# A change to a kernel

A Trainium2 kernel in raw Bass. Each change is traced through the code before it is run; then its result is given, and at the end why.

## The inputs

From the reference program:

~~~python
D_MODEL = 1024
BATCH = 1
SEQ = 512
DEPTH = 2
DEC_BATCH = 1
DEC_SEQ = 64
PAST_LEN = 1024
CHUNK = 64
HEAD_DIM = 64
A_HEADS = 4
A_WIDTH = A_HEADS * HEAD_DIM
A_BAND_CHUNKS = 8
A_WINDOW = A_BAND_CHUNKS * CHUNK
REL_MAX = 128
REL_SIZE = REL_MAX + CHUNK
B_HEADS = 8
B_WIDTH = B_HEADS * HEAD_DIM
Q_BLOCK = 128
C_GROUPS = 4
C_GROUP_W = 64
C_WIDTH = C_GROUPS * C_GROUP_W
C_CHUNK = 128
N_BRANCH = 3
P_TOTAL = 3 * A_WIDTH + 3 * B_WIDTH + B_HEADS + 2 * C_WIDTH + N_BRANCH * D_MODEL
D_FF = 2752
FFN_RES = 0.5
N_MOD = 9
RMS_EPS = 1e-6
NEG_INF = -1e30
FORGET_BIAS_INIT = 3.0
kernel_name = "hybrid_streaming_encoder_step"
_drawn_inputs = setup_inputs
def setup_inputs(seed: int = 0) -> dict:
    key = jax.random.key(seed)
    ks = jax.random.split(key, 26)
    def nrm(k, shape, s=1.0):
        return jax.random.normal(k, shape, jnp.float32) * s
    a_rows = min(A_WINDOW, PAST_LEN)
    return {
        "x_prompt": nrm(ks[0], (BATCH, SEQ, D_MODEL)),
        "x_sample": nrm(ks[1], (DEC_BATCH, DEC_SEQ, D_MODEL)),
        "c_prompt": nrm(ks[2], (BATCH, D_MODEL)),
        "c_sample": nrm(ks[3], (DEC_BATCH, D_MODEL)),
        "cache_a_k": nrm(ks[4], (DEPTH, DEC_BATCH, a_rows, A_HEADS, HEAD_DIM)),
        "cache_a_v": nrm(ks[5], (DEPTH, DEC_BATCH, a_rows, A_HEADS, HEAD_DIM)),
        "cache_b_k": nrm(ks[6], (DEPTH, DEC_BATCH, PAST_LEN, B_HEADS, HEAD_DIM)),
        "cache_b_v": nrm(ks[7], (DEPTH, DEC_BATCH, PAST_LEN, B_HEADS, HEAD_DIM)),
        "cache_b_logf": jax.nn.log_sigmoid(FORGET_BIAS_INIT + nrm(ks[8], (DEPTH, DEC_BATCH, PAST_LEN, B_HEADS))),
        "w_ada": nrm(ks[9], (DEPTH, D_MODEL, N_MOD * D_MODEL), 0.5 * D_MODEL ** -0.5),
        "b_ada": nrm(ks[10], (DEPTH, N_MOD * D_MODEL), 0.02),
        "norm_g": 1.0 + nrm(ks[11], (DEPTH, 6, D_MODEL), 0.01),
        "ffn_w1": nrm(ks[12], (DEPTH, 2, D_MODEL, 2 * D_FF), D_MODEL ** -0.5),
        "ffn_w2": nrm(ks[13], (DEPTH, 2, D_FF, D_MODEL), D_FF ** -0.5),
        "w_in": nrm(ks[14], (DEPTH, D_MODEL, P_TOTAL), D_MODEL ** -0.5),
        "b_forget": FORGET_BIAS_INIT + nrm(ks[15], (DEPTH, B_HEADS), 0.1),
        "b_gate": nrm(ks[16], (DEPTH, N_BRANCH * D_MODEL), 0.02),
        "a_rel_bias": nrm(ks[17], (DEPTH, A_HEADS, REL_SIZE), 0.5),
        "c_vnorm_g": 1.0 + nrm(ks[18], (DEPTH, C_WIDTH), 0.01),
        "c_spatial_w": nrm(ks[19], (DEPTH, C_GROUPS, C_CHUNK, C_CHUNK), C_CHUNK ** -0.5),
        "c_spatial_b": 1.0 + nrm(ks[20], (DEPTH, C_GROUPS, C_CHUNK), 0.1),
        "w_br_a": nrm(ks[21], (DEPTH, A_WIDTH, D_MODEL), A_WIDTH ** -0.5),
        "w_br_b": nrm(ks[22], (DEPTH, B_WIDTH, D_MODEL), B_WIDTH ** -0.5),
        "w_br_c": nrm(ks[23], (DEPTH, C_WIDTH, D_MODEL), C_WIDTH ** -0.5),
        "w_out": nrm(ks[24], (DEPTH, D_MODEL, D_MODEL), D_MODEL ** -0.5),
    }
def setup_inputs(seed=0):
    import zlib
    import numpy as np
    out = dict(_drawn_inputs(seed))
    spreads = {}
    factors = {'cache_b_logf': 46.388,
     'norm_g': 5.156,
     'b_gate': 8.0,
     'a_rel_bias': 3.011,
     'c_vnorm_g': 22.884,
     'cache_b_v': 3.444,
     'b_forget': 4.128}
    for name, (base, spread) in spreads.items():
        noise = np.random.default_rng([zlib.crc32(name.encode()), seed]).standard_normal(out[name].shape)
        drawn = base * np.exp(spread * noise) if base else spread * noise
        out[name] = jnp.asarray(drawn.astype(out[name].dtype))
    for name, factor in factors.items():
        out[name] = (out[name] * factor).astype(out[name].dtype)
    return out
~~~

## The kernel

This version passes the check below. Parts that the changes do not touch are left out, as marked.

~~~python
import itertools
import numpy as np
import concourse.bass as bass
from concourse import mybir
F32 = mybir.dt.float32
F32R = mybir.dt.float32r
ACT = mybir.ActivationFunctionType
ALU = mybir.AluOpType
AXX = mybir.AxisListType.X
P = 128
D_MODEL = 1024
SEQ = 512
DEC = 64
TOK = SEQ + DEC
HALF = TOK // 2
# ... lines 16 to 18 left out
HD = 64
# ... lines 20 to 24 left out
KD = D_MODEL // P
KF = -(-D_FF // P)
N_MOD = 9
N_ADA = N_MOD * KD
NT = 5
# ... lines 30 to 32 left out
A_PAIRS, B_PAIRS = A_HEADS // 2, B_HEADS // 2
NP = A_PAIRS + B_PAIRS
UNITS = 10
TWINS = UNITS // 2
SEGS_A, SEGS_B = 10, 11
NSEG = B_PAIRS * SEGS_B + A_PAIRS * SEGS_A
PROBS = 3
# ... lines 40 to 42 left out
NCONST, NMASK = 2, 3
F_PROMPT, F_SAMPLE, F_CACHED = slice(0, 32), slice(32, 40), slice(64, 128)
# ... lines 45 to 52 stand in the diff
CHUNK_COLS = CHUNK_TILES * P
GATE_AT, GATE_COLS = 3, KD * P // 4
# ... lines 55 to 58 left out
CHUNKS = [("f1a", F1_CHUNKS), ("f2a", KF), ("tri", 3 * (NP + 1)), ("uc", 2), ("gate", 4 * KD), ("out", KD),
          ("f1b", F1_CHUNKS), ("f2b", KF)]
TRI_PAIRS = [0, 1, 2] + [(g + T + 1) % 2 for T in range(1, NP + 1) for g in range(3)]
# ... lines 62 to 73 left out
    half, units, at = 0, [], {}
    for stage, mods in ADA_STAGES:
        at[stage] = len(units)
        for part in (0, 1) if mods else ():
            half ^= part
            units += [(stage, half, m * KD + t) for m in mods for t in range(KD)]
    at[None] = len(units)
# ... lines 81 to 98 left out
    at, base = [0] * (len(counts[0]) - 1), {}
    for name, *n in counts:
        base[name] = tuple(at)
        at = [x + y for x, y in zip(at, n)]
# ... lines 103 to 115 left out
BOTH = (0, 1)
F2_PIECES = [(o, BOTH) for o in range(KD - 1)] + [(KD - 1, (0,)), (KD - 1, (1,))]
BANDS = 4
BAND = P // BANDS
# ... lines 120 to 126 left out
PIECES = (F2_PIECES, OUT_PIECES, F2_PIECES)
PIECE_AT = (0, len(F2_PIECES), len(F2_PIECES) + len(OUT_PIECES))
N_PIECES = sum(len(x) for x in PIECES)
# ... lines 130 to 133 left out
H_GROUPS = ((0, 1), (1, 2), (2, 4), (4, 6), (6, 8))
OUT_H = ((0, 4), (4, 6), (6, 8))
def pieces(j, b=None):
    want = BOTH if b is None else (b,)
    return [p for p, (_, halves) in enumerate(PIECES[j]) if halves == want]
def y_pair(j, o):
    if j != 1:
        return (o + 1) % 2, o // 2
    if o == KD - 3:
        return 2, 0
    return o % 2, o // 2 - (o == KD - 1)
def last_piece(j, b):
# ... lines 146 to 153 stand in the diff
def is_last(l, j):
    return l == DEPTH - 1 and j == 2
# ... lines 156 to 159 left out
        self.sem = nc.alloc_semaphore(name)
        self.per_layer, self.slots, self.step = per_layer, slots, step
    def done(self, l, n):
        return (l * self.per_layer + n + 1) * self.step + self.slots
# ... lines 164 to 171 left out
STAGE_ENDS = (35, 59, 83, 107, 130, (NP - 1) * TRI + 4 * KD)
HEAD_WORK = (1, 1, 2, 2, 1, 2, 1, 1)
WORK = HEAD_WORK + (0, 1, 2, 0) + (0, 2, 2, 0) * (TWINS - 2)
# ... lines 175 to 178 left out
    for at in (17, 21, 14, 5, 3, 2, 22, 18, 10, 7, 6):
# ... lines 180 to 184 left out
    done, end = STAGE_ENDS[st - 1] if st else LEAD, st * TRI + (part + 1) * KD
# ... lines 186 to 208 left out
assert len(SOFTMAXES) % PROBS == 0
def place(u):
    return SOFTMAXES.index(u) % PROBS
def last_user(u):
    n = SOFTMAXES.index(u) - PROBS
    v = SOFTMAXES[n] + (SOFTMAXES[n] == SU)
    return v if n >= 0 else v - UNITS
def build_program(nc, ins, outs):
    arena = [(nc.sbuf_base + 31) // 32 * 32]
    def sb(name, shape, dt=F32, at=None):
        n = int(np.prod(shape[1:])) * 4
        if at is None and n >= ALIGN * SLOTS:
            arena[0] = (arena[0] + ALIGN - 1) // ALIGN * ALIGN
        if at is None:
            at = arena[0]
            arena[0] += (n + 31) // 32 * 32
# ... lines 225 to 240 stand in the diff
    w_lo = sb("w_lo", [P, SLOTS, CHUNK_COLS], F32R)
    w_in = sb("w_raw", [P, SLOTS, CHUNK_COLS], at=w_at)
    ada_at = arena[0]
    c_half = sb("c_half", [P, 2, ADA_K])
    ada_w = sb("ada_w", [P, 2, ADA_K])
    mask = sb("mask", [P, NMASK, P], at=ada_at)
# ... lines 247 to 262 stand in the diff
    hid = sb("hid", [P, KF - 1, TOK], at=big + KF * TOK * 4)
    rms = sb("rms", [P, 3, TOK], at=big + 2 * TOK * 4)
    sq_h = sb("sq_h", [P, KD, TOK], at=big + 5 * TOK * 4)
    sq_in = sb("sq_in", [P, KD, XW], at=xl_at)
    start_bands = sb("start_bands", [P, TOK], at=big + 5 * TOK * 4)
    first_at = big + 7 * TOK * 4
# ... lines 269 to 272 left out
    ada_sum = sb("ada_sum", [P, 2, P], at=start_at + 256)
    c_rows = sb("c_rows", [2, D_MODEL], at=start_at + 256 + 2 * P * 4)
# ... lines 275 to 283 stand in the diff
    SC = PAST + DEC
    at = [att]
# ... lines 286 to 291 left out
    prob = sa("prob", [P, PROBS, SC])
# ... lines 293 to 299 left out
    v_tok_c = sb("v_tok_c", [P, NT, 256], at=sp_at)
    w_mix = sb("w_mix", [P, C_GROUPS, P], at=sp_at + NT * 1024)
    c_gain = sb("c_gain", [P, 256], at=sp_at + NT * 1024 + 2048)
# ... lines 303 to 308 left out
    v_tok = sa("v_tok", [P, NT, P])
# ... lines 310 to 314 left out
    logf = sa("logf", [P, NT, B_HEADS])
# ... lines 316 to 319 left out
    ps = nc.alloc_psum_tensor("ps", [P, 8, 512], F32)
    pair = [ps[:, 2 * p:2 * p + 2, 0:HALF] for p in range(4)]
    sum_y = [ps[:, bank, 0:HALF] for bank in (4, 7)]
    def shifted(p):
        return ps[:, 2 * p + 1, HALF:HALF + SH]
    ada_out = [ps[:, bank, 0:ADA_K] for bank in (5, 6)]
    start_ps = ps[:, 5:7, 0:HALF]
# ... lines 327 to 337 left out
    f_prompt = nc.dram_tensor("f_prompt", (DEPTH, B_HEADS, SEQ), F32, kind="Internal").ap()
    f_cached = nc.dram_tensor("f_cached", (DEPTH, B_HEADS, PAST), F32, kind="Internal").ap()
# ... lines 340 to 345 stand in the diff
    lo_ready = S("lo_ready", 0)
    chunk_done = S("chunk_done", 0)
# ... lines 348 to 362 left out
    prod_hi = S("prod_hi", 2 * KF + KD)
    prod_lo = S("prod_lo", 2 * KF + KD)
# ... lines 365 to 375 left out
    shift_high = S("shift_high", 3, 1)
    y_half = S("y_half", N_HALVES)
    sq_ready = S("sq_ready", N_PIECES)
    z_half = S("z_half", 3)
    y_added = S("y_added", N_PIECES, 2)
    sum_y_ready = S("sum_y_ready", 6)
    est_ready = S("est_ready", 6)
    y_norm_step = S("y_norm_step", 6 * 3)
    z_scaled = S("z_scaled", 6 * len(H_GROUPS))
# ... lines 385 to 441 left out
    o_high = S("o_high", NP * TWINS + 2)
    o_taken = S("o_taken", NP * TWINS + 2, 1)
# ... lines 444 to 453 left out
    def shifts(l, n):
        at = (l * N_MOD + 3 * n) * KD
        return ada_all[:, at:at + KD, :]
# ... lines 457 to 464 left out
    def _(sp):
# ... lines 466 to 496 left out
        def exchange_tail(l, f):
            sp.wait_ge(tail_made.sem, tail_made.done(l, f))
            sp.dma_start(tail_ug[0:TAIL, :], tail_gu[TAIL:P, :]).then_inc(tail_in.sem, 16)
            sp.dma_start(tail_ug[TAIL:P, :], tail_gu[0:TAIL, :]).then_inc(tail_in.sem, 16)
# ... lines 501 to 531 left out
        for b in BOTH:
            for k0, k1 in OUT_H:
                sp.wait_ge(h_ready.sem, h_ready.done(DEPTH - 1, h_index(2, b, k1 - 1)))
                sp.dma_start(outs["h"][:, k0:k1, columns(b)], h[:, k0:k1, columns(b)]).then_inc(out_h.sem, 16)
    @block.tensor
    def _(pe):
        credits(pe, [prob_turned, o_summed])
        mm, turn_in = nc.tensor.matmul, nc.tensor.transpose
        def split_tile(out, c, t, hi, lo, cols, first, last, halves=BOTH):
            s = c % SLOTS
            wh, wl = w_hi[:, s, t * P:(t + 1) * P], w_lo[:, s, t * P:(t + 1) * P]
            for n, (w, xx) in enumerate(((wh, hi), (wh, lo), (wl, hi))):
                for b in halves[::-1] if n == 1 else halves:
                    width = cols(b).stop - cols(b).start
                    r = mm(ps[:, 2 * out + b, 0:width], w, xx[:, cols(b)],
                           start=first and n == 0, stop=last and n == 2)
            return r
        def tail_tile(out, c, t, halves):
            s, k = c % SLOTS, KF - 1
            for w in (w_hi, w_lo):
                for b in halves:
                    r = mm(ps[:, 2 * out + b, 0:HALF], w[:, s, t * P:(t + 1) * P], hid_hi[:, k, columns(b)],
# ... lines 554 to 559 left out
        def whole_chunk(l, ph, i, p, group, hi, lo, cols, gate=None):
            c = chunk(l, ph, i)
            chunk_ready(c)
            pair_free(l, ph, p, group)
            for t in range(KD):
                if gate is not None:
                    gate(t)
                r = split_tile(p, c, t, hi[:, t, :], lo[:, t, :], cols, t == 0, t == KD - 1)
            r.then_inc(chunk_done.sem, 1)
        def x_half(l, ph, s, k, b):
# ... lines 570 to 582 stand in the diff
            for k in range(KD):
                n = k % BANDS
                r = mm(pair[3][n * BAND:(n + 1) * BAND, b, :], const[:, ONES, 0:BAND], sq_h[:, k, columns(b)],
# ... lines 586 to 588 left out
        def sum_of_h(l, j):
            pe.wait_ge(bands_taken.sem, bands_taken.done(l, j))
            for b in BOTH:
                r = mm(pair[3][:, b, :], const[:, ONES, :], sq_h[:, 0, columns(b)], start=True, stop=True)
# ... lines 593 to 636 left out
        def start_squares():
            for part in (0, 1):
                pe.wait_ge(start_sq.sem, start_sq.done(0, 2 * part + 1))
                pe.wait_ge(start_sq_more.sem, start_sq_more.done(0, 2 * part + 1))
# ... lines 641 to 647 stand in the diff
            for b in BOTH:
                r = mm(start_ps[:, b, :], const[:, ONES, :], start_bands[:, columns(b)], start=True, stop=True)
            r.then_inc(start_stat.sem, 1)
        def first_ada(i):
# ... lines 652 to 654 left out
            for k in range(KD):
                for j in range(4):
                    r = mm(first_ps[i][32 * j:32 * j + 32, :], cond_s[:, 2 * k:2 * k + 32],
                           ada_first[:, 2 * m + half, k, j * P:(j + 1) * P], start=k == 0, stop=k == KD - 1)
            r.then_inc(first_used.sem, 1)
        def ada_turn_in(i):
            pe.wait_ge(ada_copied.sem, ada_copied.done(0, i))
            turn_in(first_turn[i], ada_sum[:, i % 2, :], const[:, IDENT, :]).then_inc(ada_turned.sem, 1)
        def ffn(l, ab, n):
# ... lines 664 to 668 left out
            whole_chunk(l, ph, 3, 1, 1, x_hi, x_lo, moving,
                        gate=(lambda t: t == BANDS_AT and sum_of_h(*((l, n - 1) if n else (l - 1, 2))))
                        if l or n else None)
            for i in range(2, KF):
                whole_chunk(l, ph, 2 * i, 0, i - 1, x_hi, x_lo, moving)
                if i < KF - 1:
                    whole_chunk(l, ph, 2 * i + 1, 1, i, x_hi, x_lo, moving)
# ... lines 676 to 679 left out
            for o in range(KD - 1):
                p, group = y_pair(n, o)
                pair_free(l, ph, p, group)
                for t in f2_tiles(o):
# ... lines 684 to 686 left out
                    if o == 0:
                        pe.wait_ge(prod_lo.sem, prod_lo.done(l, at + k))
                    if k < KF - 1:
                        r = split_tile(p, c, t % CHUNK_TILES, hid_hi[:, k, :], hid_lo[:, k, :], columns,
# ... lines 691 to 698 left out
            p, group = y_pair(n, o)
            pair_free(l, ph, p, group)
            for b in BOTH:
                for t in f2_tiles(o):
# ... lines 703 to 707 left out
                    if k < KF - 1:
                        r = split_tile(p, c, t % CHUNK_TILES, hid_hi[:, k, :], hid_lo[:, k, :], columns,
# ... lines 710 to 715 left out
                        r.then_inc(chunk_done.sem, 1)
            if is_last(l, n):
# ... lines 718 to 724 stand in the diff
                    c, (p, group) = chunk(l, "out", i), y_pair(1, i)
                    if b == 0:
                        chunk_ready(c)
                        if p < 2:
                            pair_free(l, "out", p, group)
# ... lines 730 to 736 stand in the diff
                project_tile(l, T, j)
        def project_ahead(l, j):
            if j < (NP - 1) * TRI:
                project_tile(l, 2 + j // TRI, j % TRI)
            elif j < (NP - 1) * TRI + 2 * KD:
                project_more(l, "uc", j - (NP - 1) * TRI)
            else:
                project_more(l, "gate", j - (NP - 1) * TRI - 2 * KD)
        def project_tile(l, T, j):
# ... lines 746 to 750 left out
            r = split_tile(p, c, k, x_hi[:, k, :], x_lo[:, k, :], moving, k == 0, k == KD - 1)
            if k == KD - 1:
                r.then_inc(chunk_done.sem, 1)
        def project_more(l, ph, j):
# ... lines 755 to 759 left out
            r = split_tile(s, c, k, x_hi[:, k, :], x_lo[:, k, :], moving, k == 0, k == KD - 1)
# ... lines 761 to 829 left out
        def stage(l, st, cached, seg0, work):
# ... lines 831 to 852 left out
            def turn(u):
# ... lines 854 to 858 left out
                if u // 2 == SAMPLE:
                    blocks = sample_blocks(u - SU, cached)
                    if blocks[-1][0] >= 2 * S_PART:
                        pe.wait_ge(o_taken.sem, o_taken.free(l, st * TWINS + SAMPLE))
# ... lines 863 to 874 left out
            def weigh(pair_no):
# ... lines 876 to 878 left out
                pe.wait_ge(o_taken.sem, o_taken.free(l, n))
# ... lines 880 to 902 left out
            pe.wait_ge(o_taken.sem, o_taken.free(l, st * TWINS))
# ... lines 904 to 948 left out
        def merge(l):
            for m in range(KD):
# ... lines 951 to 959 left out
                if m == 0:
                    pe.wait_ge(o_taken.sem, o_taken.done(l, NP * TWINS + 1))
# ... lines 962 to 984 left out
    def _(act):
        credits(act, [prob_t_ready, acc_free[0]])
        A, copy = nc.scalar.activation, nc.scalar.copy
        begun = [0]
        def split_hi():
# ... lines 990 to 998 left out
            copy(w_hi[:, c % SLOTS, :], w_in[:, c % SLOTS, :]).then_inc(hi_ready.sem, 1)
        def chunk_over(l, ph, i):
            act.wait_ge(chunk_done.sem, chunk_done.done(0, chunk(l, ph, i)))
        def ffn_up(l, ab):
# ... lines 1003 to 1014 left out
            for i in range(KF - 1):
# ... lines 1016 to 1022 left out
                for g, part in ((0, slice(0, SEQ)), (1, slice(SEQ, TOK))):
                    r = A(sil[:, i, part], sil[:, i, part], ACT.Silu, bias=c_col[:, 2 * (i % 2), g:g + 1])
                r.then_inc(sil_ready.sem, 1)
                act.wait_ge(hid_ready.sem, hid_ready.done(l, mine + i))
                copy(hid_hi[:, i, :], hid[:, i, :]).then_inc(prod_hi.sem, 1)
# ... lines 1028 to 1031 left out
            A(tail_gu[0:TAIL, :], tail_gu[0:TAIL, :], ACT.Silu)
            A(tail_ug[TAIL:P, :], tail_ug[TAIL:P, :], ACT.Silu).then_inc(sil_ready.sem, 1)
            act.wait_ge(hid_ready.sem, hid_ready.done(l, mine + KF - 1))
            copy(hid_hi[:, KF - 1, :], tail_hid[:, :]).then_inc(prod_hi.sem, 1)
        def first_raw(l, ab):
            ph = "f1" + ab
            for s, dst in ((1, hid[:, 0, :]), (0, sil[:, 0, :]), (2, sil[:, 1, :])):
                chunk_over(l, ph, s)
                copy(c_col[:, s, :], shifted(s))
                r = copy(two(dst), pair[s])
# ... lines 1042 to 1044 left out
        def take_bands(l, j):
            act.wait_ge(bands_ready.sem, bands_ready.done(l, j))
            A(two(sq_h[:, 0, :]), pair[3], ACT.Copy, scale=1.0 / BAND).then_inc(bands_taken.sem, 1)
        def estimate_h(l, j):
            act.wait_ge(sum_h_ready.sem, sum_h_ready.done(l, j))
            A(two(rms[:, EST, :]), pair[3], ACT.Ln, scale=1.0 / D_MODEL, bias=eps_t[:, 0:1])
            act.drain()
            A(rms[:, EST, :], rms[:, EST, :], ACT.Exp, scale=-0.5).then_inc(est_h_ready.sem, 1)
        def evict(l, j, p):
            o, halves = PIECES[j][p]
# ... lines 1055 to 1065 stand in the diff
                    r.then_inc(acc_free[out].sem, 1)
            elif o == KD - 1:
                r.then_inc(z_half.sem, 1)
        def estimate(l, j, b):
            act.wait_ge(sum_y_ready.sem, sum_y_ready.done(l, 2 * j + b))
            A(rms[:, EST, columns(b)], sum_y[b], ACT.Ln, scale=1.0 / D_MODEL, bias=eps_t[:, 0:1])
            act.drain()
# ... lines 1073 to 1084 stand in the diff
            for p in pieces(j):
                done(p)
# ... lines 1087 to 1139 left out
        def out_down(l):
# ... lines 1141 to 1149 left out
                    chunk_over(l, "out", i)
            full_tiles(l, 1, full)
# ... lines 1152 to 1158 stand in the diff
        def start_estimate():
            act.wait_ge(start_stat.sem, start_stat.done(0, 0))
            A(two(rms[:, EST, :]), start_ps, ACT.Ln, scale=1.0 / D_MODEL, bias=eps_t[:, 0:1])
            act.drain()
            A(rms[:, EST, :], rms[:, EST, :], ACT.Exp, scale=-0.5).then_inc(start_est.sem, 1)
        def before_pairs(l):
            for s in range(3):
                chunk_over(l, "tri", s)
                copy(c_col[:, s, :], shifted(s))
                r = copy(two(nxt[:, s, :]), pair[s])
# ... lines 1169 to 1179 left out
            A(fx[:, 2, :, :], fx[:, 1, :, :], ACT.Exp).then_inc(f_exp.sem, 1)
            act.wait_ge(vc_turned.sem, vc_turned.done(l, 0))
            for t in range(NT):
                m = P if t < 4 else DEC
                src = ps[0:m, 5 + t // 2, (t % 2) * 256:(t % 2) * 256 + 256]
                A(v_tok_c[0:m, t, :], src, ACT.Square, accum_out=c_stat[0:m, 0, t:t + 1])
            act.drain()
            for t in range(NT):
                m = P if t < 4 else DEC
                src = ps[0:m, 5 + t // 2, (t % 2) * 256:(t % 2) * 256 + 256]
                copy(v_tok_c[0:m, t, :], src)
            act.drain()
            A(c_stat[:, 1, :], c_stat[:, 0, :], ACT.Sqrt, scale=1.0 / 256, bias=eps_t[:, 0:1]
# ... lines 1193 to 1214 left out
        def stage(l, st, cached, seg0, o_tile, last):
# ... lines 1216 to 1219 left out
            copy(v_tok[0:DEC, 4, :], v_more).then_inc(v_ready.sem, 1)
            def expo(u):
# ... lines 1222 to 1224 left out
                A(prob[0:m, p, 0:nk], prob[0:m, p, 0:nk], ACT.Exp, scale=-1.0, bias=row[0:m, SHIFT, p:p + 1],
                  accum_out=row[0:m, TOTAL_P, p:p + 1]).then_inc(exp_ready.sem, 2 if u == SU else 1)
            def take_turned(u):
# ... lines 1228 to 1232 left out
                act.wait_ge(o_summed.sem, o_summed.free(l, st * TWINS + u // 2))
# ... lines 1234 to 1249 left out
            def take_o(pair_no):
# ... lines 1251 to 1253 left out
                copy(o_hi[:, o_tile, i * P:i * P + m], att_out[:, 0:m]).then_inc(o_high.sem, 1)
# ... lines 1255 to 1274 left out
            if not last:
                for c in (0, 1):
                    act.wait_ge(oc_made.sem, oc_made.done(l, c))
                    copy(o_hi[:, NP + c, :], nxt[:, c, :]).then_inc(o_high.sem, 1)
            take_o(TWINS - 1)
        def merge(l):
            act.preload_act_table(ACT.Sigmoid)
            for m in range(KD):
                g0, g1 = GROUP_AT["gate"]
                for br, (s, group) in enumerate(((0, g0 + 3 * m), (1, g1 + 3 * m), (0, g0 + 3 * m + 1))):
# ... lines 1285 to 1287 left out
                    for g, part in ((0, slice(0, SEQ)), (1, slice(SEQ, TOK))):
                        r = A(sig[:, br, part], sig[:, br, part], ACT.Sigmoid, bias=c_col[:, br, g:g + 1])
# ... lines 1290 to 1296 stand in the diff
        act.wait_ge(c_rows_in.sem, c_rows_in.done(0, 0))
        A(c_rows[:, :], c_rows[:, :], ACT.Silu).then_inc(c_rows_made.sem, 1)
# ... lines 1299 to 1316 left out
        for l in range(DEPTH):
# ... lines 1318 to 1325 left out
            act.wait_ge(kv_free.sem, kv_free.done(l, NP - 1))
# ... lines 1327 to 1331 left out
    def _(dve):
        credits(dve, [acc_free[1], y_added, scores_taken, o_taken])
        V = nc.vector
        begun = [0]
        def split_lo():
# ... lines 1337 to 1342 left out
            if chunk_cols(c) == GATE_COLS:
                raw = w_in[:, s, 0:GATE_COLS].rearrange("p (k n) -> p k n", n=BAND)
                for g in BOTH:
                    scale = pre_scale[:, 1, :, g:g + 1].to_broadcast((P, KD, BAND))
# ... lines 1347 to 1350 left out
            V.tensor_tensor(w_lo[:, s, :], w_in[:, s, :], w_hi[:, s, :], ALU.subtract).then_inc(lo_ready.sem, 1)
# ... lines 1352 to 1367 left out
        def ffn_up(l, ab):
# ... lines 1369 to 1372 left out
            for i in range(KF - 1):
# ... lines 1374 to 1394 left out
                for g, part in ((0, slice(0, SEQ)), (1, slice(SEQ, TOK))):
                    r = V.scalar_tensor_tensor(out=hid[:, i, part], in0=hid[:, i, part],
                                               scalar=c_col[:, 2 * (i % 2) + 1, g:g + 1], in1=sil[:, i, part],
                                               op0=ALU.add, op1=ALU.mult)
                r.then_inc(hid_ready.sem, 1)
                dve.wait_ge(prod_hi.sem, prod_hi.done(l, at + i))
                V.tensor_tensor(hid_lo[:, i, :], hid[:, i, :], hid_hi[:, i, :], ALU.subtract
                                ).then_inc(prod_lo.sem, 1)
# ... lines 1403 to 1407 left out
            take(tail_gu[:, :], 0, 2 * (i % 2)).then_inc(acc_free[0].sem, 1)
            dve.drain()
            for g, part in ((0, slice(0, SEQ)), (1, slice(SEQ, TOK))):
                r = V.tensor_scalar(tail_gu[:, part], tail_gu[:, part], c_col[:, 2 * (i % 2), g:g + 1], None, ALU.add)
# ... lines 1412 to 1415 left out
            V.tensor_tensor(tail_hid[:, :], tail_gu[:, :], tail_ug[:, :], ALU.mult).then_inc(hid_ready.sem, 1)
            dve.wait_ge(prod_hi.sem, prod_hi.done(l, at + i))
            upper = hid_hi[TAIL:P, i, :]
            V.tensor_tensor(upper, tail_hid[TAIL:P, :], upper, ALU.subtract).then_inc(prod_lo.sem, 1)
        def take(dst, p, c):
            V.tensor_tensor(two(dst), pair[p], two(r2[:, :]), ALU.mult)
            return V.tensor_copy(c_col[:, c, :], shifted(p))
        def add_y(l, j, p):
            o, halves = PIECES[j][p]
# ... lines 1425 to 1433 stand in the diff
                dve.wait_ge(y_added.sem, y_added.done(l, n - 1))
# ... lines 1435 to 1441 stand in the diff
                fold_pre(*following(l, j))
            dve.sem_inc(post_ready.sem, 1)
# ... lines 1444 to 1449 left out
            if not is_last(l, j):
                low_shift(*following(l, j), shift_high.done(l, j))
        def newton(out, est, var, total):
            V.scalar_tensor_tensor(out=var, in0=est, scalar=-0.5 / D_MODEL, in1=est, op0=ALU.mult, op1=ALU.mult)
            dve.drain()
            V.scalar_tensor_tensor(out=var, in0=total, scalar=D_MODEL * EPS, in1=var, op0=ALU.add, op1=ALU.mult)
            dve.drain()
            V.scalar_tensor_tensor(out=out, in0=var, scalar=1.5, in1=est, op0=ALU.add, op1=ALU.mult)
            dve.drain()
        def norm_of_y(l, j, b, step):
            cols, n = columns(b), (2 * j + b) * 3 + step
# ... lines 1461 to 1465 left out
            elif step == 1:
                dve.wait_ge(y_norm_step.sem, y_norm_step.done(l, n - 1))
                r = V.scalar_tensor_tensor(out=var, in0=sum_y[b], scalar=D_MODEL * EPS, in1=var, op0=ALU.add,
                                           op1=ALU.mult)
            else:
                dve.wait_ge(y_norm_step.sem, y_norm_step.done(l, n - 1))
                r = V.scalar_tensor_tensor(out=rms[:, R1, cols], in0=var, scalar=1.5, in1=est, op0=ALU.add,
                                           op1=ALU.mult)
            r.then_inc(y_norm_step.sem, 1)
        def norm_of_h(l, j):
            dve.wait_ge(est_h_ready.sem, est_h_ready.done(l, j))
            newton(two(r2[:, :]), two(rms[:, EST, :]), two(rms[:, VAR, :]), pair[3])
            dve.sem_inc(norm_made.sem, 1)
        def scale_z(l, j, b, i):
            k0, k1 = H_GROUPS[i]
# ... lines 1481 to 1497 stand in the diff
            out, group = y_pair(j, KD - 1)
            last_acc = acc_free[out].done(l, GROUP_AT[("f2a", "out", "f2b")[j]][out] + group)
# ... lines 1500 to 1594 left out
        def start_rms():
            dve.wait_ge(start_est.sem, start_est.done(0, 0))
# ... lines 1597 to 1603 stand in the diff
        def ada_add(i):
            m, half = FIRST_PARTS[i]
            dve.wait_ge(ada_turned.sem, ada_turned.done(0, i))
            k0 = m * KD + half * KD // 2
            mine = ada_all[:, k0:k0 + KD // 2, :]
            V.tensor_tensor(mine, first_turn[i].rearrange("p (j x) -> p j x", j=4)[:, :, 0:2], mine, ALU.add
                            ).then_inc(ada_added.sem, 1)
            dve.drain()
        def fold_first(half):
            ks = slice(half * KD // 2, (half + 1) * KD // 2)
            for g in (0, 1):
                V.scalar_tensor_tensor(out=pre_scale[:, 0, ks, g], in0=modulation(0, 1, g)[:, ks], scalar=1.0,
                                       in1=norm_g[:, 0, 0, ks], op0=ALU.add, op1=ALU.mult)
# ... lines 1617 to 1620 left out
        def fold_pre(l, n):
            for g in (0, 1):
                V.scalar_tensor_tensor(out=pre_scale[:, n, :, g], in0=modulation(l, 3 * n + 1, g), scalar=1.0,
                                       in1=norm_g[:, l, 2 * n, :], op0=ALU.add, op1=ALU.mult)
            dve.drain()
        def fold_post(l, n):
            for g in (0, 1):
                V.scalar_tensor_tensor(out=post_gate[:, n, :, g], in0=modulation(l, 3 * n + 2, g),
# ... lines 1629 to 1631 left out
        def later_tiles(l):
# ... lines 1633 to 1637 left out
            for t in range(5, -1, -1):
                dve.drain()
                V.tensor_tensor(later_f[:, :, t], later_f[:, :, t + 1], cache_f[:, :, t + 1], ALU.add)
# ... lines 1641 to 1681 left out
        def before_pairs(l):
# ... lines 1683 to 1690 left out
            V.tensor_copy(c_col[:, 6, :], shifted(p)).then_inc(acc_free[p].sem, 1)
# ... lines 1692 to 1730 left out
        def take_q(l, T):
# ... lines 1732 to 1737 left out
            V.tensor_scalar(c_col[:, 3, :], shifted(p), HD ** -0.5, None, ALU.mult).then_inc(acc_free[p].sem, 1)
# ... lines 1739 to 1755 left out
        def take_u(l, c):
            dve.wait_ge(chunk_done.sem, chunk_done.done(0, chunk(l, "uc", c)))
            if c == 0:
                dve.wait_ge(q_staged.sem, q_staged.done(l, NP - 1))
# ... lines 1760 to 1775 left out
        def stage(l, st, cached, seg0, o_tile, last):
# ... lines 1777 to 1807 left out
            def sample_logits(p, own, segs):
                halves = [(hh, slice(hh * HD, hh * HD + HD)) for hh in (0, 1)]
# ... lines 1810 to 1836 left out
            def take_o(pair_no):
                _, i, m, _, _, _ = unit_shape(2 * pair_no, cached)
                n, cols = st * TWINS + pair_no, slice(i * P, i * P + m)
                dve.wait_ge(o_high.sem, o_high.done(l, n + 2 * (n == NP * TWINS - 1)))
                V.tensor_tensor(o_lo[:, o_tile, cols], att_out[:, 0:m], o_hi[:, o_tile, cols], ALU.subtract
                                ).then_inc(o_taken.sem, 1)
# ... lines 1843 to 1876 left out
            if not last:
                for c in (0, 1):
                    dve.wait_ge(o_high.sem, o_high.done(l, NP * TWINS - 1 + c))
                    V.tensor_tensor(o_lo[:, NP + c, :], nxt[:, c, :], o_hi[:, NP + c, :], ALU.subtract
                                    ).then_inc(o_taken.sem, 1)
            take_o(TWINS - 1)
        def merge(l):
            for m in range(KD):
                g0, g1 = GROUP_AT["gate"]
                for br, s in enumerate((0, 1, 0)):
# ... lines 1887 to 1892 left out
                    V.tensor_tensor(two(sig[:, br, :]), pair[p], two(r2[:, :]), ALU.mult)
                    V.tensor_scalar(c_col[:, br, :], shifted(p), b_gate[:, br, m:m + 1], None, ALU.add
                                    ).then_inc(acc_free[s].sem, 1)
                if m:
                    dve.wait_ge(prod_hi.sem, prod_hi.done(l, KF + m - 1))
                dve.wait_ge(sig_ready.sem, sig_ready.done(l, 3 * m))
                dve.wait_ge(branch_done.sem, branch_done.done(l, 2 * m))
                V.tensor_tensor(two(msum[:, :]), two(sig[:, 0, :]), pair[1], ALU.mult).then_inc(acc_free[1].sem, 1)
# ... lines 1901 to 1903 left out
                V.tensor_tensor(two(mtmp[:, :]), two(sig[:, 1, :]), pair[0], ALU.mult).then_inc(acc_free[0].sem, 1)
                dve.drain()
                V.tensor_tensor(msum[:, :], msum[:, :], mtmp[:, :], ALU.add)
                dve.drain()
                dve.wait_ge(sig_ready.sem, sig_ready.done(l, 3 * m + 2))
                dve.wait_ge(chunk_done.sem, chunk_done.done(0, chunk(l, "gate", 4 * m + 3)))
                V.tensor_tensor(two(mtmp[:, :]), two(sig[:, 2, :]), pair[1], ALU.mult).then_inc(acc_free[1].sem, 1)
# ... lines 1911 to 1917 stand in the diff
        V.memset(eps_t[:, :], EPS)
        dve.drain()
# ... lines 1920 to 1957 left out
        for l in range(DEPTH):
# ... lines 1959 to 1962 left out
                stage(l, b, PAST, b * SEGS_B, b + A_PAIRS, True)
            seg0 = B_PAIRS * SEGS_B
# ... lines 1965 to 1970 stand in the diff
            ffn_down(l, "b", 2)
    @block.gpsimd
    def _(pool):
# ... lines 1974 to 1984 left out
        def ada_loads(l, ph):
            for u in range(ADA_AT[l, ph], ADA_ENDS[l, ph]):
                _, half, n = ADA_UNITS[u]
                cols = slice(half * ADA_K, (half + 1) * ADA_K)
# ... lines 1989 to 2004 left out
        def sample_decay_rows(l, b):
            for hh in (0, 1):
                rows, g = slice(hh * HD, hh * HD + HD), b * 2 + hh
# ... lines 2008 to 2025 left out
        def stage(l, st, k_tile, v_tile, after):
# ... lines 2027 to 2034 left out
            pool.wait_ge(o_summed.sem, o_summed.done(l, st * TWINS + SAMPLE))
# ... lines 2036 to 2167 left out
    def sample(t, heads, before=None):
# ... lines 2169 to 2178 left out
~~~

## The check

Each version is built for the chip and then run in the instruction-level simulator with its race detector on. The run must end, and the outputs must be finite and agree with the reference within bounds. A version can fail by a data race, a semaphore race, a deadlock, NaN or inf, wrong values, a read of memory that it has not written, or a refusal by the build. The simulator fills memory that was never written with NaN and refuses most reads of bytes that still belong to an earlier tile.

## Change 1, to the kernel above

~~~diff
--- before.py
+++ after.py
@@ -45,8 +45,10 @@
 IDENT, ONES = range(NCONST)
 TRI_GT, CAUSAL, TRI_LE = range(NMASK)
 SH = 2
-XW = 608
+XH = 320
+XW = 2 * XH
 ALIGN = 128
+X_OFF = 64
 GAP = 512
 TRI = 3 * KD
 CHUNK_TILES = KD
@@ -146,8 +148,14 @@
     return PIECE_AT[j] + pieces(j, b)[-1]
 def columns(b):
     return slice(b * HALF, (b + 1) * HALF)
+def split_columns(b):
+    return slice(b * XH, b * XH + HALF)
 def moving(b):
-    return columns(0) if b == 0 else slice(HALF, TOK + SH)
+    return slice(b * XH, b * XH + HALF + (SH if b else 0))
+SHIFT_COLS = slice(XH + HALF, XH + HALF + SH)
+PAD_COLS = slice(HALF, XH)
+def in_split(b, part):
+    return slice(part.start + b * (XH - HALF), part.stop + b * (XH - HALF))
 def spans(halves):
     all_spans = [(0, 0, slice(0, HALF)), (1, 0, slice(HALF, SEQ)), (1, 1, slice(SEQ, TOK))]
     return [s for s in all_spans if s[0] in halves]
@@ -225,16 +233,6 @@
         assert at + n <= nc.sbuf_usable_end, (name, at + n, nc.sbuf_usable_end)
         return nc.alloc_sbuf_tensor_at(name, shape, dt, offset=at)
     h = sb("h", [P, KD, TOK])
-    x_at = arena[0]
-    x_hi = sb("x_hi", [P, KD, XW], F32R)
-    xl_at = arena[0]
-    x_lo = sb("x_lo", [P, KD, XW], F32R)
-    z = sb("z", [P, KD, XW], at=x_at)
-    acc_y = sb("acc_y", [P, XW], at=xl_at)
-    sq = sb("sq", [P, 2, XW], at=xl_at + 2 * XW * 4)
-    tail_gu = sb("tail_gu", [P, TOK], at=xl_at + 4 * XW * 4)
-    tail_ug = sb("tail_ug", [P, TOK], at=xl_at + 5 * XW * 4)
-    tail_hid = sb("tail_hid", [P, TOK], at=xl_at + 6 * XW * 4)
     w_hi = sb("w_hi", [P, SLOTS, CHUNK_COLS], F32R)
     w_at = arena[0]
     w_gate = sb("w_gate", [P, SLOTS, CHUNK_COLS], at=w_at - SLOTS * CHUNK_COLS * 4)
@@ -247,16 +245,28 @@
     c_bias = sb("c_bias", [P, 2, P], at=ada_at + NMASK * P * 4)
     fx = sb("fx", [P, 6, NT, B_HEADS], at=ada_at + (NMASK + 2) * P * 4)
     const = sb("const", [P, NCONST, P])
+    x_at = arena[0] + X_OFF
+    x_hi = sb("x_hi", [P, KD, XW], F32R, at=x_at)
+    xl_at = x_at + KD * XW * 4
+    x_lo = sb("x_lo", [P, KD, XW], F32R, at=xl_at)
+    arena[0] = xl_at + KD * XW * 4
+    z = sb("z", [P, KD, XW], at=x_at)
+    acc_y = sb("acc_y", [P, XW], at=xl_at)
+    sq = sb("sq", [P, 2, XW], at=xl_at + 2 * XW * 4)
+    tail_gu = sb("tail_gu", [P, TOK], at=xl_at + 4 * XW * 4)
+    tail_ug = sb("tail_ug", [P, TOK], at=xl_at + 5 * XW * 4)
+    tail_hid = sb("tail_hid", [P, TOK], at=xl_at + 6 * XW * 4)
+    pads = z[:, :, PAD_COLS]
+    pre_scale = pads[:, :, 0:6].rearrange("p k (n g) -> p n k g", g=2)
+    post_gate = pads[:, :, 6:12].rearrange("p k (n g) -> p n k g", g=2)
+    c_col = pads[:, :, 12:14]
+    c_stat = pads[:, 0:3, 14:14 + NT]
+    row = pads[:, 0:3, 20:20 + PROBS]
     eps_t = sb("eps", [P, 1])
     ada_all = sb("ada_all", [P, DEPTH * N_ADA, 2])
     norm_g = sb("norm_g", [P, DEPTH, 6, KD])
-    pre_scale = sb("pre_scale", [P, 3, KD, 2])
-    post_gate = sb("post_gate", [P, 3, KD, 2])
     r2 = sb("r2", [P, TOK])
-    c_col = sb("c_col", [P, 8, 2])
-    c_stat = sb("c_stat", [P, 3, NT])
-    row = sb("row", [P, 3, PROBS])
-    big = (arena[0] + ALIGN - 1) // ALIGN * ALIGN
+    big = arena[0] + (ALIGN - arena[0]) % (2 * ALIGN)
     hid_hi = sb("hid_hi", [P, KF, TOK], F32R, at=big)
     hid_lo = sb("hid_lo", [P, KF - 1, TOK], F32R, at=big + KF * TOK * 4)
     sil = sb("sil", [P, KF, TOK], at=big)
@@ -275,9 +285,9 @@
     o_hi = sb("o_hi", [P, KD, TOK], F32R, at=big)
     o_lo = sb("o_lo", [P, KD, TOK], F32R, at=big + KD * TOK * 4 + GAP)
     att = big + 2 * KD * TOK * 4 + GAP
-    m_hi = sb("m_hi", [P, KD, TOK], F32R, at=att)
-    m_lo = sb("m_lo", [P, KD, TOK], F32R, at=att + KD * TOK * 4 + GAP // 2)
-    mx = att + 2 * KD * TOK * 4 + GAP // 2
+    m_hi = sb("m_hi", [P, KD, XW], F32R, at=att + X_OFF)
+    m_lo = sb("m_lo", [P, KD, XW], F32R, at=att + X_OFF + KD * XW * 4)
+    mx = att + X_OFF + 2 * KD * XW * 4
     sig = sb("sig", [P, 3, TOK], at=mx)
     msum = sb("msum", [P, TOK], at=mx + 3 * TOK * 4)
     mtmp = sb("mtmp", [P, TOK], at=mx + 4 * TOK * 4)
@@ -340,6 +350,8 @@
     f_sample = nc.dram_tensor("f_sample", (DEPTH, B_HEADS, DEC), F32, kind="Internal").ap()
     def two(ap):
         return ap.rearrange("p (b n) -> p b n", b=2)
+    def halves_of(ap):
+        return two(ap)[:, :, 0:HALF]
     S = lambda *a, **k: Signal(nc, *a, **k)
     raw_full = [S(f"raw_full{s}", 0, step=16) for s in range(SLOTS)]
     hi_ready = S("hi_ready", 0)
@@ -570,13 +582,13 @@
             return split_tile(s, chunk(l, ph, s), k, x_hi[:, k, :], x_lo[:, k, :], moving, k == 0, k == KD - 1, (b,))
         def sum_of_y(l, j, b):
             pe.wait_ge(y_added.sem, y_added.done(l, last_piece(j, b)))
-            mm(sum_y[b], const[:, ONES, :], acc_y[:, columns(b)], start=True, stop=True).then_inc(sum_y_ready.sem, 1)
+            mm(sum_y[b], const[:, ONES, :], acc_y[:, split_columns(b)], start=True, stop=True).then_inc(sum_y_ready.sem, 1)
         def last_sum_of_y(l, j):
             p = last_piece(j, 1)
             pe.wait_ge(y_added.sem, y_added.done(l, p - 1))
-            mm(sum_y[1], const[:, ONES, :], acc_y[:, columns(1)], start=True, stop=False)
+            mm(sum_y[1], const[:, ONES, :], acc_y[:, split_columns(1)], start=True, stop=False)
             pe.wait_ge(sq_ready.sem, sq_ready.done(l, p))
-            mm(sum_y[1], const[:, ONES, :], sq[:, p % 2, columns(1)], start=False, stop=True
+            mm(sum_y[1], const[:, ONES, :], sq[:, p % 2, split_columns(1)], start=False, stop=True
                ).then_inc(sum_y_ready.sem, 1)
         def bands_of_h(l, j, b):
             pe.wait_ge(sq_h_ready.sem, sq_h_ready.done(l, x_index(j, b, KD - 1)))
@@ -641,7 +653,7 @@
                 for b in BOTH:
                     for n, k in enumerate((2 * part, 2 * part + 1, KD // 2 + 2 * part, KD // 2 + 2 * part + 1)):
                         r = mm(start_ps[n * BAND:(n + 1) * BAND, b, :], const[:, ONES, 0:BAND],
-                               sq_in[:, k, columns(b)], start=part == 0, stop=part == 1)
+                               sq_in[:, k, split_columns(b)], start=part == 0, stop=part == 1)
             r.then_inc(start_summed.sem, 1)
         def start_sum():
             pe.wait_ge(start_taken.sem, start_taken.done(0, 0))
@@ -718,7 +730,7 @@
                 last_sum_of_y(l, n)
         def out_products(l):
             for i in range(KD - 3):
-                whole_chunk(l, "out", i, *y_pair(1, i), m_hi, m_lo, columns,
+                whole_chunk(l, "out", i, *y_pair(1, i), m_hi, m_lo, split_columns,
                             gate=(lambda t: pe.wait_ge(prod_lo.sem, prod_lo.done(l, KF + t))) if i == 0 else None)
             for b in BOTH:
                 for i in OUT_HALVED:
@@ -730,7 +742,7 @@
                     for k in range(KD):
                         if b and i == KD - 3 and k == 5:
                             sum_of_y(l, 1, 0)
-                        r = split_tile(p, c, k, m_hi[:, k, :], m_lo[:, k, :], columns, k == 0, k == KD - 1, (b,))
+                        r = split_tile(p, c, k, m_hi[:, k, :], m_lo[:, k, :], split_columns, k == 0, k == KD - 1, (b,))
                     r.then_inc(chunk_done.sem if b else y_half.sem, 1)
         def project(l, T, j0, j1):
             for j in range(j0, j1):
@@ -1055,11 +1067,11 @@
             n, out = PIECE_AT[j] + p, y_pair(j, o)[0]
             act.wait_ge(y_added.sem, y_added.free(l, n))
             if halves == BOTH:
-                A(two(sq[:, n % 2, 0:TOK]), pair[out], ACT.Square).then_inc(sq_ready.sem, 1)
+                A(halves_of(sq[:, n % 2, :]), pair[out], ACT.Square).then_inc(sq_ready.sem, 1)
             else:
-                A(sq[:, n % 2, columns(halves[0])], pair[out][:, halves[0], :], ACT.Square).then_inc(sq_ready.sem, 1)
+                A(sq[:, n % 2, split_columns(halves[0])], pair[out][:, halves[0], :], ACT.Square).then_inc(sq_ready.sem, 1)
             for b, g, part in spans(halves):
-                r = A(z[:, o, part], pair[out][:, b, part.start - b * HALF:part.stop - b * HALF],
+                r = A(z[:, o, in_split(b, part)], pair[out][:, b, part.start - b * HALF:part.stop - b * HALF],
                       ACT.Identity, scale=post_gate[:, j, o, g:g + 1])
             if 1 in halves:
                 if out < 2:
@@ -1073,12 +1085,12 @@
             A(rms[:, EST, columns(b)], rms[:, EST, columns(b)], ACT.Exp, scale=-0.5).then_inc(est_ready.sem, 1)
         def make_x(l, n, b, k):
             for _, g, part in spans((b,)):
-                r = A(x_hi[:, k, part], h[:, k, part], ACT.Copy, scale=pre_scale[:, n, k, g:g + 1])
+                r = A(x_hi[:, k, in_split(b, part)], h[:, k, part], ACT.Copy, scale=pre_scale[:, n, k, g:g + 1])
             r.then_inc(x_high.sem, 1)
         def square_h(l, j, b, k):
             A(sq_h[:, k, columns(b)], h[:, k, columns(b)], ACT.Square).then_inc(sq_h_ready.sem, 1)
         def high_shift(l, n):
-            copy(x_hi[:, :, TOK:TOK + SH], shifts(l, n)).then_inc(shift_high.sem, 1)
+            copy(x_hi[:, :, SHIFT_COLS], shifts(l, n)).then_inc(shift_high.sem, 1)
         def full_tiles(l, j, done):
             act.preload_act_table_set("natural_log_exp_and_others")
             act.wait_ge(post_ready.sem, post_ready.done(l, j))
@@ -1152,7 +1164,7 @@
             boundary(l, 1, half)
         def start_bands_out():
             for k in range(KD // 2):
-                A(sq_in[:, k, 0:TOK], h[:, k, :], ACT.Square).then_inc(start_sq.sem, 1)
+                A(halves_of(sq_in[:, k, :]), two(h[:, k, :]), ACT.Square).then_inc(start_sq.sem, 1)
             act.preload_act_table_set("natural_log_exp_and_others")
             act.wait_ge(start_summed.sem, start_summed.done(0, 0))
             A(two(start_bands[:, :]), start_ps, ACT.Copy, scale=1.0 / BAND).then_inc(start_taken.sem, 1)
@@ -1290,7 +1302,7 @@
                     r.then_inc(sig_ready.sem, 1)
                 split_hi()
                 act.wait_ge(merged.sem, merged.done(l, m))
-                copy(m_hi[:, m, :], msum[:, :]).then_inc(prod_hi.sem, 1)
+                copy(halves_of(m_hi[:, m, :]), two(msum[:, :])).then_inc(prod_hi.sem, 1)
         act.wait_ge(cond_in.sem, cond_in.done(0, 0))
         act.wait_ge(eps_ready.sem, eps_ready.done(0, 0))
         A(cond_s[:, 0:2 * KD], cond[:, :, :].rearrange("p k g -> p (k g)"), ACT.Silu).then_inc(cond_ready.sem, 1)
@@ -1425,9 +1437,9 @@
             n = PIECE_AT[j] + p
             dve.wait_ge(sq_ready.sem, sq_ready.done(l, n))
             if halves == BOTH:
-                total, more = two(acc_y[:, 0:TOK]), two(sq[:, n % 2, 0:TOK])
+                total, more = halves_of(acc_y[:, :]), halves_of(sq[:, n % 2, :])
             else:
-                total, more = acc_y[:, columns(halves[0])], sq[:, n % 2, columns(halves[0])]
+                total, more = acc_y[:, split_columns(halves[0])], sq[:, n % 2, split_columns(halves[0])]
             if o == 0:
                 V.tensor_copy(total, more).then_inc(y_added.sem, 1)
             else:
@@ -1435,7 +1447,7 @@
                 V.tensor_tensor(total, total, more, ALU.add).then_inc(y_added.sem, 1)
         def low_shift(l, n, index):
             dve.wait_ge(shift_high.sem, index)
-            V.tensor_tensor(x_lo[:, :, TOK:TOK + SH], shifts(l, n), x_hi[:, :, TOK:TOK + SH], ALU.subtract)
+            V.tensor_tensor(x_lo[:, :, SHIFT_COLS], shifts(l, n), x_hi[:, :, SHIFT_COLS], ALU.subtract)
         def full_tiles(l, j, begin):
             fold_post(l, j)
             if not is_last(l, j):
@@ -1481,17 +1493,18 @@
             r1 = rms[:, R1:R1 + 1, columns(b)].to_broadcast((P, k1 - k0, HALF))
             if i == 0:
                 dve.wait_ge(y_norm_step.sem, y_norm_step.done(l, (2 * j + b) * 3 + 2))
-            V.tensor_tensor(z[:, k0:k1, columns(b)], z[:, k0:k1, columns(b)], r1, ALU.mult).then_inc(z_scaled.sem, 1)
+            V.tensor_tensor(z[:, k0:k1, split_columns(b)], z[:, k0:k1, split_columns(b)], r1, ALU.mult).then_inc(z_scaled.sem, 1)
         def new_h(l, j, b, i):
             k0, k1 = H_GROUPS[i]
             dve.wait_ge(z_scaled.sem, z_scaled.done(l, h_index(j, b, k0)))
-            V.tensor_tensor(h[:, k0:k1, columns(b)], h[:, k0:k1, columns(b)], z[:, k0:k1, columns(b)], ALU.add
+            V.tensor_tensor(h[:, k0:k1, columns(b)], h[:, k0:k1, columns(b)], z[:, k0:k1, split_columns(b)], ALU.add
                             ).then_inc(h_ready.sem, 1)
         def x_low(l, n, b, k):
             dve.wait_ge(x_high.sem, x_high.done(l, x_index(n, b, k)))
             for _, g, part in spans((b,)):
-                r = V.scalar_tensor_tensor(out=x_lo[:, k, part], in0=h[:, k, part],
-                                           scalar=pre_scale[:, n, k, g:g + 1], in1=x_hi[:, k, part],
+                xs = in_split(b, part)
+                r = V.scalar_tensor_tensor(out=x_lo[:, k, xs], in0=h[:, k, part],
+                                           scalar=pre_scale[:, n, k, g:g + 1], in1=x_hi[:, k, xs],
                                            op0=ALU.mult, op1=ALU.subtract)
             r.then_inc(x_ready.sem, 1)
         def boundary(l, j):
@@ -1597,7 +1610,7 @@
             newton(two(r2[:, :]), two(rms[:, EST, :]), two(rms[:, VAR, :]), start_ps)
         def start_squares():
             for k in range(KD // 2, KD):
-                V.tensor_tensor(sq_in[:, k, 0:TOK], h[:, k, :], h[:, k, :], ALU.mult).then_inc(start_sq_more.sem, 1)
+                V.tensor_tensor(halves_of(sq_in[:, k, :]), two(h[:, k, :]), two(h[:, k, :]), ALU.mult).then_inc(start_sq_more.sem, 1)
         def ada_copy(i):
             dve.wait_ge(first_used.sem, first_used.done(0, i))
             V.tensor_copy(ada_sum[:, i % 2, :], first_ps[i]).then_inc(ada_copied.sem, 1)
@@ -1911,7 +1924,7 @@
                 dve.drain()
                 V.tensor_tensor(msum[:, :], msum[:, :], mtmp[:, :], ALU.add).then_inc(merged.sem, 1)
                 dve.wait_ge(prod_hi.sem, prod_hi.done(l, KF + m))
-                V.tensor_tensor(m_lo[:, m, :], msum[:, :], m_hi[:, m, :], ALU.subtract).then_inc(prod_lo.sem, 1)
+                V.tensor_tensor(halves_of(m_lo[:, m, :]), two(msum[:, :]), halves_of(m_hi[:, m, :]), ALU.subtract).then_inc(prod_lo.sem, 1)
             modulated_all(l, "gate")
         V.memset(c_stat[:, :, :], 1.0)
         V.memset(cond_s[:, :], 0.0)
@@ -1965,6 +1978,7 @@
             stage(l, B_PAIRS, A_WIN, seg0, 0, True)
             stage(l, B_PAIRS + 1, A_WIN, seg0 + SEGS_A, 1, False)
             dve.wait_ge(kv_free.sem, kv_free.done(l, NP - 1))
+            dve.wait_ge(o_taken.sem, o_taken.done(l, NP * TWINS + 1))
             merge(l)
             out_down(l)
             ffn_up(l, "b")
~~~

### Trace

1. The hunks, in order.
- Constants: `XH = 320`, `XW` 608 to 640, `X_OFF = 64`.
- Helpers `split_columns`, `moving`, `SHIFT_COLS`, `PAD_COLS`, `in_split`.
- `x_hi`, `x_lo`, `z`, `acc_y`, `sq`, `tail_*` leave the front of the arena and come after `const`.
- `pre_scale`, `post_gate`, `c_col`, `c_stat`, `row` become views of `z[:, :, PAD_COLS]`; `big` gets a new rounding.
- `m_hi`, `m_lo` widen to `XW`; `mx`, hence `sig`, `msum`, `mtmp`, move up.
- `halves_of` is added.
- PE: reads of `acc_y`, `sq`, `sq_in`, `m_hi`, `m_lo` use split columns.
- ACT: `evict`, `make_x`, `high_shift`, `start_bands_out`, `merge` use split columns.
- DVE: `add_y`, `low_shift`, `scale_z`, `new_h`, `x_low`, `start_squares`, `merge` likewise.
- DVE: a new wait on `o_taken` before `merge(l)`.

2. Column arithmetic. `HALF` = 288. Half 0 is 0:288, half 1 is 320:608, `SHIFT_COLS` = 608:610, `PAD_COLS` = 288:320. `moving(1)` = 320:610, width 290, so the shift columns land in PSUM columns 288:290, which `shifted(p)` reads. `in_split(1, 288:512)` = 320:544 and `in_split(1, 512:576)` = 544:608. `halves_of` of a 640 row gives [P, 2, 288] at offsets 0 and 320, the same as `split_columns`. Writers and readers agree: `evict` writes `z` where `scale_z` and `new_h` read, `make_x` writes `x_hi` where `x_low` and `moving` read.

3. Can any `x_hi` or `z` access reach the pad columns? Writes cover 0:288, 320:608 and 608:610; matmul reads cover 0:288 and 320:610. None enters 288:320. The small views take row columns 288:294, 294:300, 300:302, 302:307 (rows 0 to 2) and 308:311 (rows 0 to 2). They are disjoint. `sq_in`, `acc_y`, `sq` and `tail_*` sit at `xl_at` and above, outside `z`: `tail_hid` ends at 6·2560 + 2304 = 17664 of 20480 bytes.

4. Are the pad bytes written under the name `z` before they are read? `pre_scale` is written by `fold_first` and `fold_pre`, `post_gate` by `fold_post`, `c_stat` by `V.memset(c_stat[:, :, :], 1.0)`, `c_col` by `copy(c_col[:, s, :], shifted(s))` and `take`. These writers and the waits behind them are unchanged. All readers also go through `z`. Writes under `x_hi` touch other bytes, so the pad bytes never pass to another name. `c_col` keeps its shape [P, 8, 2] since `KD` = 8. In `pre_scale[:, 1, :, g:g + 1].to_broadcast((P, KD, BAND))` the k step becomes 640 elements, inside the row of 5120, so the partition still comes from dim 0 alone as the Trainium skill, "SBUF — State Buffer", requires. All starts are multiples of 4 bytes.

5. New addresses above `big`. Which older buffers do the wider `m_hi` and `m_lo` now cover? With `TOK`·4 = 2304: `att` = big + 36864 + 512 = big + 37376.
- Before: `m_hi` att to +18432, `m_lo` +18688 to +37120, `mx` = +37120, `sig` to +44032, `msum` to +46336, `mtmp` to +48640.
- After: `m_hi` +64 to +20544, `m_lo` +20544 to +41024, `mx` = +41024, `sig` to +47936, `msum` to +50240, `mtmp` to +52544.
`o_hi` and `o_lo` end at `att`, so they stay clear. `hid_lo` ends at big + 43·2304 = big + 99072, above `mtmp` at big + 89920, so the top of this region does not rise through these buffers.

6. The attention buffers are laid from `at = [att]` by `sa`, and `sig`, `msum`, `mtmp` now cover bytes +48640 to +52544 that the merge did not write before. The sizes and order of the `sa` buffers are in left-out lines, so which buffer lies there (`nxt`, `v_tok`, `logf`) cannot be fixed from the printed code. The test must go by the waits.

7. DVE against its own earlier reads. The last stage ends with `V.tensor_tensor(o_lo[:, NP + c, :], nxt[:, c, :], ...).then_inc(o_taken.sem, 1)` for c = 0, 1, then `take_o`, which reads `att_out`. The first DVE write of `merge` is `two(sig[:, br, :])`. Counting for l = 0: `o_taken` has 6·5 + 2 = 32 increments a layer plus one credit. `done(0, 31)` = 32 + 1 = 33, the full count; for l = 1 it is (32 + 31 + 1) + 1 = 65, again the full count. The new wait is therefore satisfiable, by DVE's own earlier instructions, and it closes DVE's reads of `nxt` and `att_out` before any write of `sig`, `msum` or `mtmp`. PE waits for the same value at `m == 0`. Only DVE increments this semaphore, one credit and then in order, so no other set of increments can meet the value.

8. ACT's reads of the same buffers against DVE's merge writes. ACT reads `nxt` in `copy(o_hi[:, NP + c, :], nxt[:, c, :]).then_inc(o_high.sem, 1)` and `att_out` in its `take_o`. DVE waits `o_high.done(l, NP * TWINS - 1 + c)` = indices 29, 30, and in `take_o` for n = 29 waits index 29 + 2 = 31, the last of 32. So all these ACT reads are complete before DVE enters `merge`. PE's attention reads precede the last `att_out`, which ACT's last copy consumes; Pool and DMA users are behind `kv_free.done(l, NP - 1)`, whose incrementing lines are left out.

9. ACT's write of `m_hi` and DVE's write of `m_lo`. `copy(halves_of(m_hi[:, m, :]), two(msum[:, :]))` follows `act.wait_ge(merged.sem, ...)`, an increment DVE makes after the new wait. `m_lo` follows `prod_hi.done(l, KF + m)`. Their extent, up to +41024, was inside the old merge area of +48640 and does not overlap the new `sig`. The pad columns of `m_hi` and `m_lo` are never written, and `split_columns` never reads them.

10. After the merge. `ffn_up` "b" writes `sil`, `hid`, `hid_hi` over this region. Old merge span in `big` terms: 37376 to 86016; new: 37440 to 89920. `hid` rows start at 50688: `m_hi` now ends at 57920 (row 3) against 55808 (row 2), and `m_lo` ends at 78400. These rows are written only after f1b chunks finish on PE, and those follow the out products, since the Trainium skill, "TensorE: Matmul & The Clock Gate", states that matmuls complete in order. `rms` and `sq_h` end at big + 13·2304 = 29952, below `att`.

11. Space. `x_hi` and `x_lo` grow by 2·8·32·4 = 2048 bytes, plus 64. Removed tensors free 192 + 192 + 64 + 64 + 64 = 576. The new `big` rounds up by at most 255. Net growth is near 1.5 to 1.8 KiB. The total cannot be formed, as `SLOTS` and several buffers are left out; moving the small tensors into pads points to a tight budget. `x_at` stays a multiple of 32. `xl_at` is defined before `sq_in` uses it, and `w_at` and `ada_at` shift together with their overlays.

12. Weighing. No printed line shows a fault certain on any schedule. The riskiest new access is DVE's write of `sig`, `msum` and `mtmp` at the raised `mx` over late attention buffers; `dve.wait_ge(o_taken.sem, o_taken.done(l, NP * TWINS + 1))` closes it together with the `o_high` waits. Remaining doubts, in order: a race through an unseen attention buffer under the raised `mx`, the arena assertion, and a name conflict between `z` pads and `x_hi`. The forecast is a pass.

Verdict before the run: it passes the check (chance of passing: 66 in 100).

### Result

The version passed the check.

## Why change 1 passed

A near version failed with a data race:

~~~text
RaceCondition: Single-core race (core 0)
WRITE(sig_89) without proper synchronization with prior op READ(next_106) which is DVE instruction #1134, but this WRITE is only synchronized with DVE instructions through #1133.
Prior Instruction I-26963 : DVE TensorTensor wait:S[o_high]>=30 out=[dt.float32r@o_lo_86_set+3456:[[4608, 128], [1, 576]]] in=[dt.float32@next_106_set:[[1728, 128], [1, 576]], dt.float32r@o_hi_85_set+3456:[[4608, 128], [1, 576]]] op=AluOpType.subtract  update:S[o_taken]++1
[cut]
~~~

From that version to this one:

~~~diff
--- before.py
+++ after.py
@@ -1979,4 +1979,5 @@
             stage(l, B_PAIRS + 1, A_WIN, seg0 + SEGS_A, 1, False)
             dve.wait_ge(kv_free.sem, kv_free.done(l, NP - 1))
+            dve.wait_ge(o_taken.sem, o_taken.done(l, NP * TWINS + 1))
             merge(l)
             out_down(l)
~~~

The weak place is the raised `mx`. Widening `m_hi` and `m_lo` moves `sig` from `att` +37120..+44032 to +41024..+47936. The near version's message shows that `sig` now lies over `next_106`, likely `nxt`. I-26963 is DVE's `V.tensor_tensor(o_lo[:, NP + c, :], nxt[:, c, :], ...)` for layer 0, c = 0: it waits `o_high>=30`, which is `done(0, 29)`, and its offset 3456 is 6·576.

The deciding rule comes from the message: a DVE write needs synchronization with an earlier DVE read of the same bytes, and queue order is not counted. Without the added line the `sig` write was synchronized only through #1133, and the read is #1134. `dve.wait_ge(o_taken.sem, o_taken.done(l, NP * TWINS + 1))` waits for 33 (65 in layer 1), the full count, which includes that read's increment.

Before the change the same lines had no such wait. `nxt` is placed in left-out lines; it likely lay under the old `msum` or `mtmp` (+44032..+48640), written after `branch_done`, likely behind PE's wait on the same `o_taken` value.

The Trainium skill, "VectorE: DVE Perf Modes", measures stale same-engine reads after writes and does not say whether a write after a read can go wrong. The chip: not run.

The trace in hindsight. Step 6 wrongly counts `sig` among the tensors that cover the bytes past +48640, where only `msum` and `mtmp` lie. Step 7 decided it: it named DVE's read of `nxt`, the `sig` write and the wait at 33 and 65. Step 6 pointed at the bytes "+48640 to +52544", but `sig` ends at +47936, so the near version's conflict lies inside the old merge area. Steps 6, 8 (`kv_free`), 10 (waits before `hid` writes) and 11 (space total) rested on left-out lines. The pass settles all three doubts of step 12 for the build and the simulator: no race under the raised `mx`, the arena assertion holds, and the `z` pads do not conflict with `x_hi`.

To carry over. When an overlay tensor moves because its neighbours grow, compare each tensor's own new byte range with what lies under it, and not only the growth of the whole area. Then find the semaphore wait, or for reads on the same engine the wait or explicit drain, that puts its first write after the last read of the older tensor.
